# Transformer trunk step with FFN, convolution, cross-attention and gated recurrence

A Trainium2 kernel in Tile, and a series of changes to it. Each change is traced through the code, then its result is given.

The kernel keeps the activations transposed in xT, with 256 prompt columns and 8 sample columns, and runs FFN, convolution, cross-attention and recurrence layers over them. `Weights` streams each weight chunk through raw tiles into a high part wh and a low part wl, and `mm3` sums three matmuls per k step into a bank of pmm. `project` runs its first chunks k step by k step and the rest chunk by chunk, and passes each bank to an evac function that reads it on VectorE. `flow.tick()` advances the weight stream and steps three lanes of generators, which carry the norms, attention heads and recurrent chains between the matmuls. Tile derives the semaphores from tile accesses and gives out slots by tag, while counters such as `first_live` and flags such as "done" bound how far each stream runs ahead.

## The inputs

The reference program's inputs, by name, type and shape:

~~~text
x_prompt: float32 [1, 256, 1024]
x_sample: float32 [8, 1, 1024]
mem_prompt: float32 [1, 256, 1024]
state_conv: float32 [1, 8, 2, 1024]
state_rec: float32 [1, 8, 8, 128, 128]
cache_mem_k: float32 [2, 8, 256, 4, 256]
cache_mem_v: float32 [2, 8, 256, 4, 256]
norm_ffn1: float32 [2, 1024]
w_ffn1_gate: float32 [2, 1024, 2816]
w_ffn1_up: float32 [2, 1024, 2816]
w_ffn1_down: float32 [2, 2816, 1024]
norm_mix: float32 [2, 1024]
w_conv_in: float32 [1, 1024, 3072]
w_conv: float32 [1, 3, 1024]
w_conv_out: float32 [1, 1024, 1024]
lb_raw: float32 [2, 1024]
w_rec_in: float32 [1, 1024, 4096]
g_rec_onorm: float32 [1, 128]
w_rec_out: float32 [1, 1024, 1024]
norm_xattn: float32 [2, 1024]
norm_mem: float32 [2, 1024]
w_xq: float32 [2, 1024, 1024]
w_xkv: float32 [2, 1024, 2048]
w_xo: float32 [2, 1024, 1024]
norm_ffn2: float32 [2, 1024]
w_ffn2_gate: float32 [2, 1024, 2816]
w_ffn2_up: float32 [2, 1024, 2816]
w_ffn2_down: float32 [2, 2816, 1024]
norm_final: float32 [1024]
~~~

## The kernel

This version passes the check below. Parts that the changes do not touch are left out, as marked.

~~~python
from contextlib import ExitStack
import concourse.bass as bass
import concourse.tile as tile
from concourse import mybir
from concourse._compat import with_exitstack
from concourse.masks import make_identity
F32 = mybir.dt.float32
F32R = mybir.dt.float32r
U8 = mybir.dt.uint8
AF = mybir.ActivationFunctionType
ALU = mybir.AluOpType
AX = mybir.AxisListType
PSUM = bass.MemoryType.PSUM
P = 128
D = 1024
KT = D // P
T = 256
NB = 8
NC = T + NB
FF = 2816
FB = FF // P
NMEM = 256
XH = 4
XD = 256
RH = 8
EPS = 1e-6
LNEXP, SILU, SIGMOID = "natural_log_exp_and_others", "silu_and_others", "sigmoid_and_others"
LEVELS = (1, 2, 4, 8, 16, 32, 64)
NLEV = len(LEVELS)
NMASK = NLEV + 1
HK = 4
RAW_BUFS = 6
W_BUFS = 6
RING = 3
HURRY = 40
STAGGER = 3
DOWN = ((0, 8), (8, 15), (15, 22))
ROWS = (
    ("norm_ffn1", 2),
# ... lines 40 to 42 left out
    ("norm_ffn2", 2),
    ("w_conv", 3),
    ("lb_raw", 2),
)
NROWS = sum(n for _, n in ROWS)
ROW0 = {name: sum(n for _, n in ROWS[:i]) for i, (name, _) in enumerate(ROWS)}
class Weights:
    def __init__(self, nc, pool):
        self.nc, self.pool = nc, pool
        self.halves, self.chunks = [], []
        self.raw, self.ready = {}, {}
        self.n_load = self.n_round = self.n_split = self.first_live = self.pos = 0
        self.lo = ("v",)
        self.pin = lambda ins: ins
    def add(self, src):
        nk = src.shape[0] // P
        hs = []
        for a in range(0, nk, HK):
            hs.append(len(self.halves))
            self.halves.append((src, a, min(a + HK, nk)))
        self.chunks.append(hs)
    def _load(self):
        i = self.n_load
        src, a, b = self.halves[i]
        raw = self.pool.tile([P, HK, 256], F32, tag="raw", name=f"raw{i}", bufs=RAW_BUFS)
        self.nc.sync.dma_start(raw[:, : b - a], src[a * P : b * P].rearrange("(k p) n -> p k n", p=P))
        self.raw[i] = raw
        self.n_load += 1
    def _round(self):
        nc, i = self.nc, self.n_round
        while self.n_load <= i:
            self._load()
        _, a, b = self.halves[i]
        wh = self.pool.tile([P, HK, 256], F32R, tag="wh", name=f"wh{i}", bufs=W_BUFS)
        self.pin(nc.scalar.copy(wh[:, : b - a], self.raw[i][:, : b - a]))
        self.ready[i] = wh
        self.n_round += 1
    def _split(self):
# ... lines 81 to 86 left out
        wl = self.pool.tile([P, HK, 256], F32R, tag="wl", name=f"wl{i}", bufs=W_BUFS)
# ... lines 88 to 91 left out
    def preload(self, n):
        while self.n_load < n:
            self._load()
    def advance(self):
        n = len(self.halves)
        if self.n_split < self.n_round:
            self._split()
        if self.n_round < n and self.n_round - self.first_live < W_BUFS:
            self._round()
        while self.n_load < n and self.n_load - self.n_split < RAW_BUFS:
            self._load()
    def get(self):
        c = self.pos
        self.pos += 1
        while self.n_split <= self.chunks[c][-1]:
            self._split()
        hs = [self.ready[i] for i in self.chunks[c]]
        return lambda k: (hs[k // HK][0][:, k % HK], hs[k // HK][1][:, k % HK])
    def release(self):
        self.first_live = self.chunks[self.pos - 1][-1] + 1
class Flow:
    def __init__(self, W):
        self.W = W
        self.lanes = ([], [], [])
    def spawn(self, lane, gen):
        self.lanes[lane].append(gen)
    def step(self):
        for lane in self.lanes:
            while lane:
                try:
                    next(lane[0])
                    break
                except StopIteration:
                    lane.pop(0)
    def tick(self):
        self.W.advance()
        self.step()
    def drain(self, lane=None):
        while any(self.lanes) if lane is None else self.lanes[lane]:
            self.step()
class Ring:
    def __init__(self, pool):
        self.pool, self.free, self.line, self.tiles, self.n = pool, RING, [], {}, 0
    def add(self, key, fill):
        self.line.append((key, fill))
    def pump(self):
        while self.free and self.line:
            key, fill = self.line.pop(0)
            t = self.pool.tile([P, 2048], F32, tag="ring", name=f"ring{self.n}", bufs=RING)
            self.n += 1
            self.free -= 1
            fill(t)
            self.tiles[key] = t
    def done(self, key):
        del self.tiles[key]
        self.free += 1
        self.pump()
@with_exitstack
def trunk_step(ctx: ExitStack, tc: tile.TileContext, ins, consts, outs, stop=None):
    nc = tc.nc
    y_prompt, y_sample, new_k, new_v, new_conv_p, new_rec_p, new_conv_s, new_rec_s = outs
    cp = ctx.enter_context(tc.tile_pool(name="cp", bufs=1))
    wp = ctx.enter_context(tc.tile_pool(name="wp", bufs=1))
    pmm = ctx.enter_context(tc.tile_pool(name="pmm", bufs=4, space=PSUM))
    paux = ctx.enter_context(tc.tile_pool(name="paux", bufs=4, space=PSUM))
    def mm_bank(name):
        return pmm.tile([P, 512], F32, tag="mm", name=name)
    def aux_bank(name):
        return paux.tile([P, 512], F32, tag="aux", name=name)
    W = Weights(nc, wp)
    flow = Flow(W)
    ring = Ring(cp)
    ident = cp.tile([P, P], F32, name="ident")
    ones_d = cp.tile([P, P], F32, name="ones_d")
    ones_h = cp.tile([P, P], F32, name="ones_h")
    ones_1 = cp.tile([P, P], F32, name="ones_1")
    eps_t = cp.tile([P, 1], F32, name="eps_t")
    sel = cp.tile([40, NB], F32R, name="sel")
    masks = cp.tile([P, NMASK, P], U8, name="masks")
    gains = cp.tile([P, KT, NROWS], F32, name="gains")
    lb = cp.tile([P, KT], F32, name="lb")
    olb = cp.tile([P, KT], F32, name="olb")
    gon = cp.tile([P, 1], F32, name="gon")
    sconv = cp.tile([P, KT, NB], F32, name="sconv")
    rmem = cp.tile([P, 2], F32, name="rmem")
    xT = cp.tile([P, KT, NC], F32, name="xT")
    memT = cp.tile([P, KT, NMEM], F32, name="memT")
    xh = cp.tile([P, KT, NC], F32R, name="xh")
    xl = cp.tile([P, KT, NC], F32R, name="xl")
    def gcol(name, layer, kt):
        r = ROW0[name] + layer
        return gains[:, kt, r : r + 1]
    def pick(b):
        return sel[:, b : b + 1].broadcast_to([40, P])
    loaded, last = [None], [None]
    def in_line(ins):
        if last[0] is not None:
            tc.add_manual_dep(
                ins.ins,
                last[0].name,
                mybir.DependencyInfo(mybir.DependencyClass.NoSync, mybir.DependencyReason.DATA),
                reason="activation table sets",
            )
        last[0] = ins.ins
    def use_set(name):
        if loaded[0] != name:
            in_line(nc.scalar.preload_act_table_set(name))
            loaded[0] = name
    def act(dst, src, func, **kw):
        in_line(nc.scalar.activation(dst, src, func, **kw))
    def rsqrt(dst, src, scale=1.0):
        n = dst.shape[0]
        use_set(LNEXP)
        act(dst, src, AF.Ln, bias=eps_t[:n], scale=scale)
        act(dst, dst, AF.Exp, scale=-0.5)
    def newton(dst, src, tmp, scale=1.0, out=None):
        if scale == 1.0:
            nc.vector.scalar_tensor_tensor(tmp, src, EPS, dst, op0=ALU.add, op1=ALU.mult)
        else:
            nc.vector.tensor_scalar(tmp, src, scale, EPS, op0=ALU.mult, op1=ALU.add)
            nc.vector.tensor_mul(tmp, tmp, dst)
        nc.vector.scalar_tensor_tensor(tmp, tmp, -0.5, dst, op0=ALU.mult, op1=ALU.mult)
        nc.vector.scalar_tensor_tensor(dst if out is None else out, tmp, 1.5, dst, op0=ALU.add, op1=ALU.mult)
    def mm3(ps, w, rh, rl, first, last, s=slice(None)):
        wh, wl = w
        nc.tensor.matmul(ps, wh[:, s], rh, start=first, stop=False)
        nc.tensor.matmul(ps, wh[:, s], rl, start=False, stop=False)
        nc.tensor.matmul(ps, wl[:, s], rh, start=False, stop=last)
    class Norm:
        def __init__(self, name, layer, after):
            self.name, self.layer, self.after = name, layer, after
            self.acc = cp.tile([P, NC], F32, tag="nacc", name=f"nacc_{name}{layer}", bufs=1)
            self.R = cp.tile([P, NC], F32, tag="R", name=f"R_{name}{layer}", bufs=2)
            self.done = False
            self.first = layer == 0 and name == "norm_ffn1"
        def kt(self, k):
            self.split(k)
            self.square(k)
        def split(self, k):
            g = gcol(self.name, self.layer, k)
            nc.scalar.activation(xh[:, k], xT[:, k], AF.Copy, scale=g)
            nc.vector.scalar_tensor_tensor(
                xl[:, k], xT[:, k], g, xh[:, k].bitcast(F32), op0=ALU.mult, op1=ALU.subtract
            )
        def square(self, k):
            if k == 0:
                nc.scalar.activation(self.acc, xT[:, k], AF.Square)
            else:
                sq = cp.tile([P, NC], F32, tag="nsq", name=f"nsq_{k}", bufs=2)
                nc.scalar.activation(sq, xT[:, k], AF.Square)
                nc.gpsimd.tensor_add(self.acc, self.acc, sq)
            if k == KT - 1:
                flow.spawn(2, self.finish())
        def finish(self):
            yield
            yield
            yield
            ps = aux_bank("ps_ms")
            nc.tensor.matmul(ps[:, :NC], ones_d, self.acc, start=True, stop=True)
            rsqrt(self.R, ps[:, :NC])
            if self.after is not None:
                use_set(self.after)
            newton(self.R, ps[:, :NC], self.acc)
            self.done = True
        def ready(self):
            if not self.done:
                flow.drain(2)
    def project(nch, rh, rl, evac, kt_major=2, need=None, before=None, late_lo=False):
        if not callable(rh):
            rh, rl = (lambda k, t=rh: t[:, k]), (lambda k, t=rl: t[:, k])
        done = 0
        if kt_major:
            ws = [W.get() for _ in range(kt_major)]
            pss = [(c, j, mm_bank(f"pj{c}_{j}")) for c in range(kt_major) for j in range(2)]
            order = [(c, k) for c in range(kt_major) for k in range(STAGGER)]
            order += [(c, k) for k in range(STAGGER, KT) for c in range(kt_major)]
            for n, (c, k) in enumerate(order):
                if before is not None and c == 0:
                    before(k)
                for j in range(2):
                    ps = pss[2 * c + j][2]
                    if late_lo:
                        for r in (rh, rl):
                            nc.tensor.matmul(
                                ps[:, :NC], ws[c](k)[0][:, j * P : j * P + P], r(k), start=k == 0 and r is rh, stop=False
                            )
                    else:
                        mm3(ps[:, :NC], ws[c](k), rh(k), rl(k), k == 0, k == KT - 1, slice(j * P, j * P + P))
                if n % kt_major == kt_major - 1 and n < len(order) - 1:
                    flow.tick()
            if late_lo:
                for c, j, ps in pss:
                    for k in range(KT):
                        nc.tensor.matmul(
                            ps[:, :NC], ws[c](k)[1][:, j * P : j * P + P], rh(k), start=False, stop=k == KT - 1
                        )
            W.release()
            if need is not None:
                need.ready()
            with tc.high_priority(offset=HURRY):
                for c, j, ps in pss:
                    evac(c, j, ps[:, :NC])
            flow.tick()
            done = kt_major
        for c in range(done, nch):
            w = W.get()
            for j in range(2):
                ps = mm_bank(f"pj{c}_{j}")
                for k in range(KT):
                    mm3(ps[:, :NC], w(k), rh(k), rl(k), k == 0, k == KT - 1, slice(j * P, j * P + P))
                    if k == KT // 2 - 1:
                        flow.tick()
                if j == 1:
                    W.release()
                with tc.high_priority(offset=HURRY):
                    evac(c, j, ps[:, :NC])
                flow.tick()
    def cols(w, c, k0=0, k1=None):
        return w[k0 : (k1 or w.shape[0]), c * 256 : (c + 1) * 256]
    def reg_ffn(name, l):
        for p in range(FB // 2):
            W.add(cols(ins[f"w_{name}_gate"][l], p))
            W.add(cols(ins[f"w_{name}_up"][l], p))
        for o in range(4):
            for a, b in DOWN:
                W.add(cols(ins[f"w_{name}_down"][l], o, a * P, b * P))
    def reg_conv():
        for p in range(4):
            for s in (4, 8, 0):
                W.add(cols(ins["w_conv_in"][0], s + p))
        for o in range(4):
            W.add(cols(ins["w_conv_out"][0], o))
    REC_ORDER = tuple((kind, p) for p in range(4) for kind in "fqi") + tuple(("g", p) for p in range(4))
    def reg_rec():
        off = {"q": 0, "f": 4, "i": 8, "g": 12}
        for kind, p in REC_ORDER:
            W.add(cols(ins["w_rec_in"][0], off[kind] + p))
        for o in range(4):
            W.add(cols(ins["w_rec_out"][0], o))
    KV_ORDER = (("k", 0), ("k", 1), ("v", 0), ("k", 2), ("v", 1), ("k", 3), ("v", 2), ("v", 3))
    def reg_att(l):
        for h in range(XH):
            W.add(cols(ins["w_xq"][l], h))
        for kind, h in KV_ORDER:
            W.add(cols(ins["w_xkv"][l], h + (XH if kind == "v" else 0)))
        for o in range(4):
            W.add(cols(ins["w_xo"][l], o))
    def start(norm):
        def fill_x(t):
            for i in range(2):
                nc.sync.dma_start(t[:, i * D : i * D + D], ins["x_prompt"][0, i * P : (i + 1) * P])
        def fill_small(t):
            nc.scalar.dma_start(t[:2, :D], ins["norm_ffn1"])
            nc.scalar.dma_start(t[:NB, D:], ins["x_sample"].rearrange("b o d -> (b o) d"))
# ... lines 346 to 358 left out
        with tc.high_priority(offset=1000):
# ... lines 360 to 363 left out
            ss, rr, rt = (cp.tile([P, 3], F32, name=n) for n in ("ss0", "rr0", "rt0"))
# ... lines 365 to 395 left out
    def prepare():
        def fill_mem(t):
            for i in range(2):
                nc.sync.dma_start(t[:, i * D : i * D + D], ins["mem_prompt"][0, i * P : (i + 1) * P])
        def fill_rows(t):
            for name, n in ROWS[1:]:
                r = ROW0[name]
                src = ins[name]
                if len(src.shape) == 3:
                    src = src.rearrange("a b d -> (a b) d")
                nc.sync.dma_start(t[r - 2 : r - 2 + n, :D], src)
            nc.sync.dma_start(t[: 2 * NB, D:], ins["state_conv"].rearrange("o b j d -> (o b j) d"))
        def fill_masks(t):
            nc.sync.dma_start(t[:, : NMASK * P], consts["masks"].rearrange("p l t -> p (l t)"))
            nc.sync.dma_start(t[:NB, D:], ins["state_conv"][0, :, 1])
# ... lines 411 to 449 left out
        tmp = cp.tile([P, KT, NB], F32, name="sconv1")
# ... lines 451 to 464 left out
        mx = cp.tile([P, KT], F32, name="mx")
        e = cp.tile([P, 2, KT], F32, name="e")
        z = cp.tile([P, KT], F32, name="z")
# ... lines 468 to 471 left out
        msum = cp.tile([P, 2], F32, name="msum")
        mtmp = cp.tile([P, 2], F32, name="mtmp")
# ... lines 474 to 483 left out
    def add_cache(l):
        def fill(kind, h, hf):
            def f(t):
                rows = ins["cache_mem_" + kind][l, 4 * hf : 4 * hf + 4].rearrange("b n h d -> (b n) h d")
                nc.sync.dma_start(
                    t.rearrange("p (c d) -> p c d", d=XD), rows[:, h].rearrange("(c p) d -> p c d", p=P)
                )
            return f
# ... lines 492 to 497 left out
    def add_states():
        def fill(p):
            def f(t):
                tv = t.rearrange("p (h b v) -> p h b v", h=2, b=NB)
                for hh in range(2):
                    nc.sync.dma_start(tv[:, hh], ins["state_rec"][0, :, 2 * p + hh].rearrange("b k v -> k b v"))
            return f
        for p in range(4):
            ring.add(("s", p), fill(p))
    def ffn(norm, nxt):
        with tc.tile_pool(name="ff", bufs=1) as fp:
            ah = fp.tile([P, FB, NC], F32R, name="ah")
            al = fp.tile([P, FB, NC], F32R, name="al")
            pend = {}
            def evac(c, j, ps):
                pair, up = divmod(c, 2)
                blk = 2 * pair + j
                if not up:
                    g = fp.tile([P, NC], F32, tag="g", name="g", bufs=4)
                    nc.vector.tensor_mul(g, ps, norm.R)
                    act(g, g, AF.Silu)
                    pend[blk] = g
                    return
                g = pend.pop(blk)
                a = fp.tile([P, NC], F32, tag="a", name="a", bufs=3)
                nc.vector.tensor_mul(a, g, ps)
                nc.scalar.copy(ah[:, blk], a)
                nc.gpsimd.tensor_sub(al[:, blk], a, ah[:, blk].bitcast(F32))
            project(FB, xh, xl, evac, need=norm, kt_major=1 if norm.first else 2, late_lo=norm.first)
            use_set(LNEXP)
            W.lo = ("p", "v")
            for o in range(4):
                if o == 3:
                    W.lo = ("v",)
                pss = [mm_bank(f"dn{o}_{j}") for j in range(2)]
                for a, b in DOWN:
                    w = W.get()
                    for j in range(2):
                        s = slice(j * P, j * P + P)
                        for k in range(a, b):
                            mm3(pss[j][:, :NC], w(k - a), ah[:, k], al[:, k], k == 0, k == FB - 1, s)
                            if k == a + HK - 1:
                                flow.tick()
                        if j == 1:
                            W.release()
                        if b == FB:
                            k = 2 * o + j
                            with tc.high_priority(offset=HURRY):
                                t = fp.tile([P, NC], F32, tag="t", name="t", bufs=2)
                                nc.vector.scalar_tensor_tensor(
                                    t, pss[j][:, :NC], 0.5, norm.R, op0=ALU.mult, op1=ALU.mult
                                )
                                nc.vector.tensor_add(xT[:, k], xT[:, k], t)
                                nxt.kt(k)
                        flow.tick()
    def out_proj(rh, rl, nxt, before=None):
        def evac(c, j, ps):
            k = 2 * c + j
            nc.vector.tensor_add(xT[:, k], xT[:, k], ps)
            nxt.kt(k)
        project(4, rh, rl, evac, before=before)
    def conv(norm, nxt):
        with tc.tile_pool(name="cv", bufs=1) as vp:
            yh = vp.tile([P, KT, NC], F32R, name="yh")
            yl = vp.tile([P, KT, NC], F32R, name="yl")
            vlast = vp.tile([P, KT, 2 + NB], F32, name="vlast")
            R2 = vp.tile([P, NC], F32, name="R2")
            pend = {}
            def evac(c, j, ps):
                pair, kind = divmod(c, 3)
                k = 2 * pair + j
                if kind == 0:
                    if k == 0:
                        nc.vector.tensor_mul(R2, norm.R, norm.R)
                    cg = vp.tile([P, NC], F32, tag="cg", name="cg", bufs=3)
                    nc.vector.tensor_mul(cg, ps, R2)
                    pend[k] = cg
                elif kind == 1:
                    v = pend[k]
                    nc.vector.tensor_mul(v, v, ps)
                    nc.gpsimd.tensor_copy(vlast[:, k, :2], v[:, P : P + 2])
                    nc.gpsimd.tensor_copy(vlast[:, k, 2:], v[:, T:])
                    cv = vp.tile([P, NC], F32, tag="cv", name="cv", bufs=3)
                    nc.scalar.activation(cv, v, AF.Copy, scale=gcol("w_conv", 2, k))
                    for w, d in ((1, 1), (0, 2)):
                        tap = gcol("w_conv", w, k)
                        dst = cv[:, d : T - d].rearrange("p (a t) -> p a t", a=2)
                        src = v[:, : T + 2 * d].rearrange("p (a t) -> p a t", a=2)[:, :, : P - d]
                        nc.vector.scalar_tensor_tensor(dst, src, tap, dst, op0=ALU.mult, op1=ALU.add)
                        for i in range(d):
                            edge = cv[:, T - 1 - i : T - i]
                            nc.vector.scalar_tensor_tensor(
                                edge, v[:, P - d + i : P - d + i + 1], tap, edge, op0=ALU.mult, op1=ALU.add
                            )
                    nc.vector.tensor_add(cv[:, T:], cv[:, T:], sconv[:, k])
                    nc.gpsimd.tensor_mul(cv, cv, norm.R)
                    pend[k] = cv
                else:
                    cv = pend.pop(k)
                    nc.vector.tensor_mul(cv, cv, ps)
                    nc.scalar.copy(yh[:, k], cv)
                    nc.vector.tensor_sub(yl[:, k], cv, yh[:, k].bitcast(F32))
            project(12, xh, xl, evac, need=norm)
            def states():
                vn = vp.tile([2 + NB, D], F32, name="vn")
                for hf in range(2):
                    yield
                    pv = aux_bank("pv")
                    for q in range(4):
                        nc.tensor.transpose(pv[: 2 + NB, q * P : q * P + P], vlast[:, 4 * hf + q], ident)
                    nc.scalar.copy(vn[:, hf * 512 : hf * 512 + 512], pv[: 2 + NB])
                for i in range(2):
                    nc.scalar.dma_start(new_conv_p[0, 0, 1 - i : 2 - i], vn[i : i + 1])
                nc.scalar.dma_start(new_conv_s[0, :, 1], vn[2:])
            flow.spawn(0, states())
            out_proj(yh, yl, nxt)
            flow.drain(0)
    def attention(l, norm, nxt):
        with tc.tile_pool(name="at", bufs=1) as ap:
            mh = ap.tile([P, KT, NMEM], F32R, name="mh")
            ml = ap.tile([P, KT, NMEM], F32R, name="ml")
            KTt, Vn, qTs, PTp = {}, {}, {}, {}
            oh = ap.tile([P, KT, NC], F32R, name="oh")
            ol = ap.tile([P, KT, NC], F32R, name="ol")
            sc = ap.tile([P, 2, XH * NB], F32, name="sc")
            PTs = ap.tile([P, 2, NB, 32], F32, name="PTs")
            oTs = ap.tile([P, KT, NB], F32, name="oTs")
            nc.gpsimd.memset(PTs, 0.0)
            zq = []
            for i in range(2):
                z = ap.tile([P, 2, 40], F32, name=f"zq{i}")
                nc.gpsimd.memset(z, 0.0)
                zq.append(z)
            def mem_split():
                for k in range(KT):
                    g = gcol("norm_mem", l, k)
                    nc.scalar.activation(mh[:, k], memT[:, k], AF.Copy, scale=g)
                    nc.vector.scalar_tensor_tensor(
                        ml[:, k], memT[:, k], g, mh[:, k].bitcast(F32), op0=ALU.mult, op1=ALU.subtract
                    )
                    yield
            def evac_q(h, j, ps):
                if j == 0:
                    qTs[h] = ap.tile([P, 2, NC], F32, tag="qT", name=f"qT{h}", bufs=4)
                nc.vector.tensor_mul(qTs[h][:, j], ps, norm.R)
                if j == 1:
                    flow.spawn(0, sample_scores(h))
                    if h == XH - 1:
                        flow.spawn(0, sample_rest())
            def do_kv(kind, h):
                w = W.get()
                ps = mm_bank(f"{kind}{h}")
                for nt in range(2):
                    o = ps[:, nt * XD : nt * XD + XD]
                    s = slice(nt * P, nt * P + P)
                    for k in range(KT):
                        wh, wl = w(k)
                        nc.tensor.matmul(o, mh[:, k, s], wh, start=k == 0, stop=False)
                        nc.tensor.matmul(o, mh[:, k, s], wl, start=False, stop=False)
                        nc.tensor.matmul(o, ml[:, k, s], wh, start=False, stop=k == KT - 1)
                        if k == 3 or (k == 7 and nt == 0):
                            flow.tick()
                W.release()
                if kind == "k":
                    dst = ap.tile([P, 2, XD], F32, tag="Kn", name=f"Kn{h}", bufs=1)
                    dram = new_k
                else:
                    dst = Vn[h] = ap.tile([P, 2, XD], F32, tag="Vn", name=f"Vn{h}", bufs=2)
                    dram = new_v
                for nt in range(2):
                    nc.scalar.activation(
                        dst[:, nt], ps[:, nt * XD : nt * XD + XD], AF.Copy, scale=rmem[:, nt : nt + 1]
                    )
                nc.scalar.dma_start(dram[l, 0, :, h].rearrange("(t p) d -> p t d", p=P), dst)
                if kind == "k":
                    flow.spawn(1, transpose_k(h, dst))
                    flow.spawn(1, prompt_scores(h))
                else:
                    flow.spawn(1, prompt_values(h))
                flow.tick()
            def transpose_k(h, kn):
                yield
                pt = aux_bank("pkt")
                for dt in range(2):
                    for nt in range(2):
                        nc.tensor.transpose(
                            pt[:, dt * NMEM + nt * P : dt * NMEM + nt * P + P], kn[:, nt, dt * P : dt * P + P], ident
                        )
                KTt[h] = ap.tile([P, 2, NMEM], F32, tag="KTt", name=f"KTt{h}", bufs=2)
                nc.vector.tensor_copy(KTt[h], pt.rearrange("p (t n) -> p t n", t=2))
                yield
            def sample_scores(h):
# ... lines 690 to 697 left out
                qn = ap.tile([40, XD], F32R, tag="qn", name="qn", bufs=2)
                nc.scalar.copy(qn, pz[:40, :XD])
                yield
                for b2 in range(NB // 2):
# ... lines 702 to 705 left out
                    for i in range(2):
                        b = 2 * b2 + i
                        for nt in range(2):
                            junk = ap.tile([P, XD], F32, tag="junk", name="junk", bufs=1)
# ... lines 710 to 722 left out
            def softmax(src, npart, rows, name):
                pr = ap.tile([npart, rows, NMEM], F32, tag=f"P{name}", name=f"P{name}", bufs=1)
                mx = ap.tile([npart, rows], F32, tag=f"mx{name}", name=f"mx{name}", bufs=2)
                zs = ap.tile([npart, rows], F32, tag=f"zs{name}", name=f"zs{name}", bufs=2)
# ... lines 727 to 736 left out
            def prompt_scores(h):
# ... lines 738 to 757 left out
                PTp[h] = ap.tile([P, 2, T], F32, tag="PT", name="PT", bufs=2)
# ... lines 759 to 776 left out
            def sample_rest():
# ... lines 778 to 792 left out
                for hf in range(2):
                    for hp in range(2):
                        ps = aux_bank("spv")
                        for hh in range(2):
                            h = 2 * hp + hh
                            t = ring.tiles[l, "v", h, hf].rearrange("p (b t d) -> p b t d", b=4, t=2)
                            for nt in range(2):
                                for j in range(4):
# ... lines 801 to 806 left out
                                    )
                            ring.done((l, "v", h, hf))
                        os = ap.tile([P, 2 * XD], F32, tag="os", name="os", bufs=1)
                        nc.scalar.copy(os, ps)
# ... lines 811 to 823 left out
                nc.vector.tensor_sub(ol[:, :, T:], oTs, oh[:, :, T:].bitcast(F32))
            flow.spawn(1, mem_split())
            project(XH, xh, xl, evac_q, need=norm)
            W.lo = ("p", "v")
            for kind, h in KV_ORDER:
                do_kv(kind, h)
            flow.drain(0)
            W.lo = ("v",)
            out_proj(oh, ol, nxt, before=lambda k: flow.drain(1) if k == 6 else None)
    def rec(norm, nxt):
        with tc.tile_pool(name="rc", bufs=1) as rp:
            oT = rp.tile([P, RH, NC], F32, name="oT")
            yh = rp.tile([P, RH, NC], F32R, name="yh")
            ms, yl = {}, {}
            qfz = rp.tile([P, RH, 32], F32, name="qfz")
            fs, ks, qs, vs = (rp.tile([P, RH, NB], F32, name=n) for n in ("fs", "ks", "qs", "vs"))
            nc.gpsimd.memset(qfz, 0.0)
            zv = []
            for i in range(2):
                z = rp.tile([P, 2, 40], F32, name=f"zv{i}")
                nc.gpsimd.memset(z, 0.0)
                zv.append(z)
            st = [dict() for _ in range(4)]
            def seconds(qf, m):
                return bass.AP(qf.tensor, qf.offset, [list(qf.ap[0]), [2 * m, P // (2 * m)], [P + m, 2], [1, m]])
            def tl(tag, bufs, shape):
                return rp.tile(list(shape), F32, tag=tag, name=tag, bufs=bufs)
            def evac(kind, p, j, ps):
                h = 2 * p + j
                s = st[p]
                if kind == "f":
                    if j == 0:
                        while p >= 2 and "squared" not in st[p - 2]:
                            flow.step()
                        s["f"] = tl("f", 2, (P, 2, NC))
                        s["kg"] = tl("kg", 2, (P, 2, NC))
                    f, kg = s["f"][:, j], s["kg"][:, j]
                    G = tl("G", 2, (P, NC))
                    nc.vector.tensor_mul(G, ps, norm.R)
                    act(f, G, AF.Sigmoid)
                    act(kg, G, AF.Sigmoid, scale=-1.0)
                    nc.vector.tensor_scalar(f, f, olb[:, h : h + 1], lb[:, h : h + 1], op0=ALU.mult, op1=ALU.add)
                    nc.vector.tensor_scalar(kg, kg, olb[:, h : h + 1], None, op0=ALU.mult)
                    if j == 1:
                        nc.vector.tensor_copy(fs[:, 2 * p : 2 * p + 2], s["f"][:, :, T:])
                        nc.vector.tensor_copy(ks[:, 2 * p : 2 * p + 2], s["kg"][:, :, T:])
                elif kind == "q":
                    if j == 0:
                        s["q"] = tl("q", 2, (P, 2, NC))
                        s["qf"] = tl("qf", 2, (P, 2, T))
                    q, qf = s["q"][:, j], s["qf"][:, j]
                    G = tl("G", 2, (P, NC))
                    nc.vector.tensor_mul(G, ps, norm.R)
                    act(q, G, AF.Sigmoid)
                    nc.vector.tensor_mul(q, q, G)
                    for i in range(2):
                        t = slice(i * P, i * P + P)
                        nc.vector.tensor_mul(qf[:, T - P - i * P : T - i * P], q[:, t], s["f"][:, j, t])
                    if j == 1:
                        nc.vector.tensor_copy(qs[:, 2 * p : 2 * p + 2], s["q"][:, :, T:])
                        nc.vector.tensor_mul(qfz[:, 2 * p : 2 * p + 2, :NB], s["q"][:, :, T:], s["f"][:, :, T:])
                        flow.spawn(0, chain(p))
                elif kind == "i":
                    if j == 0:
                        while p and "done" not in st[p - 1]:
                            flow.step()
                        s["vt"] = tl("v", 1, (P, 2, NC))
                    nc.vector.tensor_mul(s["vt"][:, j], ps, norm.R)
                    if j == 1:
                        s["v"] = s["vt"]
                        nc.vector.tensor_copy(vs[:, 2 * p : 2 * p + 2], s["v"][:, :, T:])
                        flow.spawn(1, samples(p))
                        flow.spawn(2, head_norms(p))
                else:
                    while p >= normed[0]:
                        flow.step()
                    if j == 0:
                        yl[p] = rp.tile([P, 2, NC], F32R, tag="msyl", name=f"yl{p}", bufs=5)
                    G = tl("G", 2, (P, NC))
                    nc.vector.tensor_mul(G, ps, norm.R)
                    sg = tl("sg", 2, (P, NC))
                    use_set(SIGMOID)
                    act(sg, G, AF.Sigmoid)
                    nc.vector.tensor_mul(G, G, sg)
                    nc.vector.scalar_tensor_tensor(oT[:, h], oT[:, h], gon, ms[p][:, j], op0=ALU.mult, op1=ALU.mult)
                    nc.vector.tensor_mul(oT[:, h], oT[:, h], G)
                    nc.scalar.copy(yh[:, h], oT[:, h])
                    nc.vector.tensor_sub(yl[p][:, j], oT[:, h], yh[:, h].bitcast(F32))
            def chain(p):
                s = st[p]
                f, kg, q, qf = s["f"], s["kg"], s["q"], s["qf"]
                A = tl("A", 1, (P, 2, 3, P))
                kc = tl("kc", 1, (P, 2, P))
                Ac = A[:, :, 2]
                def both(ap):
                    return ap.unsqueeze(2).broadcast_to([P, 2, 2, P])
                def halves(t, m):
                    return t.rearrange("p h (n e m) -> p h n e m", e=2, m=m)
                def firsts(m):
                    cv = halves(kc, m)
                    for i in range(2):
                        kv = halves(kg[:, :, i * P : i * P + P], m)
                        nc.scalar.copy(cv[:, :, :, i], kv[:, :, :, i])
# ... lines 927 to 998 left out
            def samples(p):
# ... lines 1000 to 1018 left out
                nc.vector.tensor_sub(z[:, :, 32:40], vs[:, hs], z[:, :, :NB])
                qk = tl("qk", 2, (P, 2, NB))
                nc.vector.tensor_mul(qk, qs[:, hs], ks[:, hs])
                nc.gpsimd.tensor_mul(
                    S0, S0, fs[:, hs].unsqueeze(3).broadcast_to([P, 2, NB, P])
                )
# ... lines 1025 to 1031 left out
                pd = pz[:, T : T + 2 * NB]
                nc.tensor.matmul(pd, ones_1, qk.rearrange("p a b -> p (a b)"), start=True, stop=True)
                vr = rp.tile([40, T], F32R, tag="vr", name="vr", bufs=1)
                nc.scalar.copy(vr, pz[:40, :T])
                nc.vector.tensor_mul(oT[:, hs, T:], vs[:, hs], pd.rearrange("p (h b) -> p h b", h=2))
                for hh in range(2):
                    h = 2 * p + hh
                    for hf in range(2):
                        lo = (2 * hh + hf) * P + 4 * hf
                        dst = oT[:, h, T + 4 * hf : T + 4 * hf + 4]
                        nc.vector.tensor_add(dst, dst, pt[:, lo : lo + 100 : 33])
                s["old"] = True
                yield
                yield
                for b2 in range(NB // 2):
                    pb = aux_bank("pb")
                    for i in range(2):
                        nc.tensor.matmul(pb[:, i * T : i * T + T], pick(2 * b2 + i), vr, start=True, stop=True)
                    for i in range(2):
                        b = 2 * b2 + i
                        for hh in range(2):
                            h = 2 * p + hh
                            nc.vector.scalar_tensor_tensor(
# ... lines 1055 to 1057 left out
                                S0[:, hh, b],
                                op0=ALU.mult,
                                op1=ALU.add,
                            )
                    yield
                for hh in range(2):
                    nc.sync.dma_start(new_rec_s[0, :, 2 * p + hh].rearrange("b k v -> k b v"), S0[:, hh])
                ring.done(("s", p))
            normed = [0]
            def head_norms(p):
                s = st[p]
                while not ("done" in s and "old" in s):
                    yield
                yield
                for hh in range(2):
                    nc.scalar.activation(s["f"][:, hh], oT[:, 2 * p + hh], AF.Square)
                yield
                yield
                ms[p] = tl("msyl", 5, (P, 2, NC))
                for hh in range(2):
                    pm = aux_bank("pm")
                    nc.tensor.matmul(pm[:, :NC], ones_h, s["f"][:, hh], start=True, stop=True)
                    nc.scalar.copy(ms[p][:, hh], pm[:, :NC])
                s["squared"] = True
                if p < 2:
                    return
                yield
                for p in range(0 if p == 2 else p, p + 1):
                    for hh in range(2):
                        v = ms[p][:, hh]
                        t, tmp = tl("R", 1, (P, NC)), tl("sg", 2, (P, NC))
                        rsqrt(t, v)
                        newton(t, v, tmp, out=v)
                    yield
                normed[0] = p + 1
            def evac_c(c, j, ps):
                kind, p = REC_ORDER[c]
                if kind == "g" and p == 0 and j == 0:
                    W.lo = ("p",)
                evac(kind, p, j, ps)
            W.lo = ("p", "v")
            project(len(REC_ORDER), xh, xl, evac_c, need=norm)
            W.lo = ("v",)
            out_proj(lambda k: yh[:, k], lambda k: yl[k // 2][:, k % 2], nxt)
    class Final:
        def __init__(self):
            self.ss = cp.tile([P, 3, KT], F32, name="fss")
            ring.add("fx", lambda t: None)
            def fill_g(t):
                nc.sync.dma_start(t[:, :D], ins["norm_final"].rearrange("(o d) -> o d", o=1).broadcast_to([P, D]))
            ring.add("fg", fill_g)
            ring.pump()
        def kt(self, k):
            if k < KT - 1:
                flow.spawn(0, self.part(k, True))
                return
            flow.drain(0)
            for _ in self.part(k, False):
                pass
            xn, gf = ring.tiles["fx"], ring.tiles["fg"]
            rs = cp.tile([P, 3], F32, name="frs")
            nc.vector.reduce_sum(rs[:, :2], self.ss[:, :2], axis=AX.X)
            nc.vector.reduce_sum(rs[:NB, 2:3], self.ss[:NB, 2:3], axis=AX.X)
            rr = cp.tile([P, 3], F32, name="frr")
            rt = cp.tile([P, 3], F32, name="frt")
# ... lines 1123 to 1132 left out
        def part(self, k, lag):
# ... lines 1134 to 1141 left out
            sq = cp.tile([P, P], F32, tag="fsq", name="fsq", bufs=1)
# ... lines 1143 to 1152 left out
        def kt(self, k):
            nc.sync.dma_start(consts["dump"][:, k], xT[:, k])
# ... lines 1155 to 1173 left out
_INS = ['x_prompt', 'x_sample', 'mem_prompt', 'state_conv', 'state_rec', 'cache_mem_k', 'cache_mem_v',
# ... lines 1175 to 1177 left out
_OUTS = [(1, 256, 1024), (8, 1, 1024), (2, 1, 256, 4, 256), (2, 1, 256, 4, 256), (1, 1, 2, 1024),
         (1, 1, 8, 128, 128), (1, 8, 2, 1024), (1, 8, 8, 128, 128)]
def _constants():
    import numpy as _np
    i = _np.arange(P)
    masks = _np.zeros((P, NMASK, P), _np.float32)
    s, t = i[:, None], i[None, :]
    for li, m in enumerate(LEVELS[1:]):
        masks[:, li] = (s // m) ^ 1 == t // m
    masks[:, NLEV - 1] = s < t
    masks[:, NLEV] = s > t
    return {"masks": masks}
def _turn(x):
    import numpy as _np
    return _np.ascontiguousarray(_np.concatenate([x[:, :P], x[:, P:][:, ::-1]], axis=1))
def kernel(**inputs):
# ... lines 1194 to 1200 left out
    for name in _INS:
# ... lines 1202 to 1205 left out
        ins[name] = nc.dram_tensor(f"in_{name}_dram", a.shape, _mybir.dt.from_np(a.dtype), kind="ExternalInput").ap()
    for name, a in _constants().items():
        arrays[f"const_{name}_dram"] = a
        consts[name] = nc.dram_tensor(f"const_{name}_dram", a.shape, _mybir.dt.from_np(a.dtype), kind="ExternalInput").ap()
    outs = [
        nc.dram_tensor(f"out_{i}_dram", shape, F32, kind="ExternalOutput").ap() for i, shape in enumerate(_OUTS)
# ... lines 1212 to 1219 left out
~~~

## The check

Each version is built for the chip and then run in the instruction-level simulator with its race detector on. The run must end, and the outputs must be finite and agree with the reference within bounds. A version can fail by a data race (a PSUM bank conflict among them), a semaphore race, a deadlock, NaN or inf, wrong values, a read of memory that it has not written, or a refusal by the build. The simulator fills memory that was never written with NaN and refuses most reads of bytes that still belong to an earlier tile. Tile gives a tile its slot at its first write; tiles of one tag take their slots in the order in which the code first writes them, while other ready work may be reordered; a deadlock over slots is found when the kernel is built.

## Change 1, to the kernel above

~~~diff
--- before.py
+++ after.py
@@ -277,7 +277,7 @@
                             )
                     else:
                         mm3(ps[:, :NC], ws[c](k), rh(k), rl(k), k == 0, k == KT - 1, slice(j * P, j * P + P))
-                if n % kt_major == kt_major - 1 and n < len(order) - 1:
+                if k < KT - 1:
                     flow.tick()
             if late_lo:
                 for c, j, ps in pss:
@@ -525,10 +525,7 @@
                 nc.gpsimd.tensor_sub(al[:, blk], a, ah[:, blk].bitcast(F32))
             project(FB, xh, xl, evac, need=norm, kt_major=1 if norm.first else 2, late_lo=norm.first)
             use_set(LNEXP)
-            W.lo = ("p", "v")
             for o in range(4):
-                if o == 3:
-                    W.lo = ("v",)
                 pss = [mm_bank(f"dn{o}_{j}") for j in range(2)]
                 for a, b in DOWN:
                     w = W.get()
@@ -824,7 +821,6 @@
                 nc.vector.tensor_sub(ol[:, :, T:], oTs, oh[:, :, T:].bitcast(F32))
             flow.spawn(1, mem_split())
             project(XH, xh, xl, evac_q, need=norm)
-            W.lo = ("p", "v")
             for kind, h in KV_ORDER:
                 do_kv(kind, h)
             flow.drain(0)
~~~

The change ticks the flow after every chunk and k step of project's first group except those with k = KT - 1, and leaves W.lo unswitched in ffn and attention. Two things are to be checked: whether W.advance at the added ticks fills no wh or wl slot whose readers cannot yet finish, and whether every lane generator stepped earlier still follows the writes it reads.

In `advance`, `_round` runs only while `self.n_round - self.first_live < W_BUFS`, and `_split` only while `self.n_split < self.n_round`. `first_live` moves only in `release`, which stands after the group's last matmul. With kt_major 2, `order` has 16 entries, and 14 now tick where 7 did; with kt_major 1 both conditions give 7. The group's two chunks keep 4 of 6 halves. However many ticks come, half i is rounded only when i - 6 is below `first_live`, so every reader of that slot is already written and none needs half i. In ffn and attention W.lo is now `("v",)`, the value from `__init__` that rec restores after its own switches.

`finish` is spawned after the last addition to `self.acc`, and `need.ready()` drains lane 2 before an evac reads R. `mem_split` reads memT and gains, which no printed line of attention writes; its 8 slices have 14 + 1 + 8 = 23 ticks before `do_kv` reads mh. `states()` is spawned once vlast is complete. Ahead of every entry the lanes have made at least as many steps, and `flow.drain(1)` still precedes k = 6.

Verdict: it passes the check.

Result: the version passed the check.

## Change 2, on top of change 1

~~~diff
--- before.py
+++ after.py
@@ -277,7 +277,7 @@
                             )
                     else:
                         mm3(ps[:, :NC], ws[c](k), rh(k), rl(k), k == 0, k == KT - 1, slice(j * P, j * P + P))
-                if k < KT - 1:
+                if n % kt_major == kt_major - 1 and n < len(order) - 1:
                     flow.tick()
             if late_lo:
                 for c, j, ps in pss:
@@ -572,20 +572,13 @@
                 elif kind == 1:
                     v = pend[k]
                     nc.vector.tensor_mul(v, v, ps)
-                    nc.gpsimd.tensor_copy(vlast[:, k, :2], v[:, P : P + 2])
-                    nc.gpsimd.tensor_copy(vlast[:, k, 2:], v[:, T:])
+                    nc.gpsimd.tensor_copy(vlast[:, k], v[:, T - 2 :])
                     cv = vp.tile([P, NC], F32, tag="cv", name="cv", bufs=3)
                     nc.scalar.activation(cv, v, AF.Copy, scale=gcol("w_conv", 2, k))
                     for w, d in ((1, 1), (0, 2)):
-                        tap = gcol("w_conv", w, k)
-                        dst = cv[:, d : T - d].rearrange("p (a t) -> p a t", a=2)
-                        src = v[:, : T + 2 * d].rearrange("p (a t) -> p a t", a=2)[:, :, : P - d]
-                        nc.vector.scalar_tensor_tensor(dst, src, tap, dst, op0=ALU.mult, op1=ALU.add)
-                        for i in range(d):
-                            edge = cv[:, T - 1 - i : T - i]
-                            nc.vector.scalar_tensor_tensor(
-                                edge, v[:, P - d + i : P - d + i + 1], tap, edge, op0=ALU.mult, op1=ALU.add
-                            )
+                        nc.vector.scalar_tensor_tensor(
+                            cv[:, d:T], v[:, : T - d], gcol("w_conv", w, k), cv[:, d:T], op0=ALU.mult, op1=ALU.add
+                        )
                     nc.vector.tensor_add(cv[:, T:], cv[:, T:], sconv[:, k])
                     nc.gpsimd.tensor_mul(cv, cv, norm.R)
                     pend[k] = cv
@@ -821,6 +814,7 @@
                 nc.vector.tensor_sub(ol[:, :, T:], oTs, oh[:, :, T:].bitcast(F32))
             flow.spawn(1, mem_split())
             project(XH, xh, xl, evac_q, need=norm)
+            W.lo = ("p", "v")
             for kind, h in KV_ORDER:
                 do_kv(kind, h)
             flow.drain(0)
~~~

The change replaces the split convolution taps and edge columns with one shifted slice per tap, fills vlast from v[:, T - 2 :], and restores the earlier tick condition and attention's W.lo. Two things are to be checked: whether v[:, : T - d] holds, column for column, the tokens d steps before cv[:, d:T], and whether vlast holds the last two prompt tokens in the order states() stores them.

`_turn` lays a prompt as `x[:, :P]` followed by `x[:, P:][:, ::-1]`, so column c holds token c below 128 and token 383 - c from 128 to 255. The taps of the version it starts from follow that: for d = 1, `src` gives columns 128 to 254 the values of 129 to 255, and `edge` gives column 255 (token 128) column 127. The new slice gives column c the value of column c - d. Columns up to 127 stay right. For d = 1, column 129 (token 254) takes token 255, a later one, and column 128 takes token 127. The whole second half is wrong for both taps, and cv carries it through yh into xT.

`v[:, T - 2 :]` has 10 columns, which fits 2 + NB. The first two are columns 254 and 255, tokens 129 and 128. `states()` stores row i of vn at `1 - i : 2 - i`, so new_conv_p receives tokens 128 and 129 in place of 254 and 255. The tick condition and W.lo move no operand. y_prompt and new_conv_p are wrong.

Verdict: it gives wrong values.

Result: the version gave wrong values.

~~~text
output 0 (1, 256, 1024): relative error 8.504e-01 (under 2e-2 is asked for); farthest at (0, 157, 596): -3.246047258377075 for 2.5377259254455566
output 1 (8, 1, 1024): relative error 3.061e-06 (under 2e-2 is asked for); farthest at (6, 0, 595): 0.7768749594688416 for 0.7768924236297607
output 2 (2, 1, 256, 4, 256): relative error 4.972e-07 (under 2e-2 is asked for); farthest at (0, 0, 117, 1, 152): -2.1307709217071533 for -2.1307759284973145
output 3 (2, 1, 256, 4, 256): relative error 4.972e-07 (under 2e-2 is asked for); farthest at (1, 0, 213, 0, 227): 3.8145060539245605 for 3.814502000808716
output 4 (1, 1, 2, 1024): relative error 1.418e+00 (under 2e-2 is asked for); farthest at (0, 0, 0, 1002): -0.2426450401544571 for 7.9133076667785645
[cut]
~~~

## Change 3, to the kernel above

~~~diff
--- before.py
+++ after.py
@@ -853,7 +853,7 @@
                 s = st[p]
                 if kind == "f":
                     if j == 0:
-                        while p >= 2 and "squared" not in st[p - 2]:
+                        while p >= 2 and "done" not in st[p - 2]:
                             flow.step()
                         s["f"] = tl("f", 2, (P, 2, NC))
                         s["kg"] = tl("kg", 2, (P, 2, NC))
@@ -870,18 +870,16 @@
                 elif kind == "q":
                     if j == 0:
                         s["q"] = tl("q", 2, (P, 2, NC))
-                        s["qf"] = tl("qf", 2, (P, 2, T))
+                        s["qf"] = tl("qf", 2, (P, 2, NC))
                     q, qf = s["q"][:, j], s["qf"][:, j]
                     G = tl("G", 2, (P, NC))
                     nc.vector.tensor_mul(G, ps, norm.R)
                     act(q, G, AF.Sigmoid)
                     nc.vector.tensor_mul(q, q, G)
-                    for i in range(2):
-                        t = slice(i * P, i * P + P)
-                        nc.vector.tensor_mul(qf[:, T - P - i * P : T - i * P], q[:, t], s["f"][:, j, t])
+                    nc.vector.tensor_mul(qf, q, s["f"][:, j])
                     if j == 1:
                         nc.vector.tensor_copy(qs[:, 2 * p : 2 * p + 2], s["q"][:, :, T:])
-                        nc.vector.tensor_mul(qfz[:, 2 * p : 2 * p + 2, :NB], s["q"][:, :, T:], s["f"][:, :, T:])
+                        nc.vector.tensor_copy(qfz[:, 2 * p : 2 * p + 2, :NB], s["qf"][:, :, T:])
                         flow.spawn(0, chain(p))
                 elif kind == "i":
                     if j == 0:
~~~

The change stores qf in the column order of q at width NC, copies qfz from it, and lets pair p take its f tile once pair p-2 is "done". Two things are to be checked: whether seconds finds in qf the halves that chain needs, and whether the accesses head_norms still makes to s["f"] of pair p-2 can finish without waiting on the new f.

`seconds` reads columns n * 2m + t and P + m + n * 2m + t of qf. For m = 64 these are 0 to 63 and 192 to 255. The removed loop put q's columns 0 to 127 at 128 of qf and 128 to 255 at 0, so the reads met q's columns 128 to 191 and 64 to 127. `_turn` reverses the second 128 tokens, so these are tokens 255 to 192 and 64 to 127, the later half of each block. `firsts` takes keys from kg's columns 0 to 63 and 192 to 255, the earlier halves. With qf in the order of q, `seconds` finds the very columns of the keys, and the later halves are not read.

`head_norms` still writes `s["f"][:, hh]` from oT and reads it in the pm matmul with ones_h; no operand there comes from the new f. The i branch of pair p - 1 has already stepped until "done" is in st[p - 2], so the new gate holds at once. qfz receives the same product. The prompt columns of oT, and with them y_prompt, are wrong.

Verdict: it gives wrong values.

Result: the version gave wrong values.

~~~text
output 0 (1, 256, 1024): relative error 1.365e-01 (under 2e-2 is asked for); farthest at (0, 206, 197): -1.434270977973938 for -0.42811280488967896
output 1 (8, 1, 1024): relative error 3.061e-06 (under 2e-2 is asked for); farthest at (6, 0, 595): 0.7768749594688416 for 0.7768924236297607
output 2 (2, 1, 256, 4, 256): relative error 4.972e-07 (under 2e-2 is asked for); farthest at (0, 0, 117, 1, 152): -2.1307709217071533 for -2.1307759284973145
output 3 (2, 1, 256, 4, 256): relative error 4.972e-07 (under 2e-2 is asked for); farthest at (1, 0, 213, 0, 227): 3.8145060539245605 for 3.814502000808716
output 4 (1, 1, 2, 1024): relative error 7.105e-07 (under 2e-2 is asked for); farthest at (0, 0, 1, 103): 3.243319511413574 for 3.243314027786255
[cut]
~~~
